# A change to a kernel

A Trainium2 kernel in Tile for eight cores. Each change is traced through the code before it is run; then its result is given, and at the end why.

## The inputs

From the reference program:

~~~python
D_MODEL = 1024
BATCH = 1
SEQ = 256
DEPTH = 2
D_MIX = D_MODEL
SB_WIDTH = D_MIX // 2
CONV_WIDTH = D_MIX - SB_WIDTH
SB_HEAD_DIM = 64
SB_HEADS = SB_WIDTH // SB_HEAD_DIM
CONV_K = 3
Q_BLOCK = 128
D_FF = 7 * D_MODEL // 2
N_EXPERTS = 8
TOP_K = 2
D_PLE = 256
N_DENSE = (DEPTH + 1) // 2
N_MOE = DEPTH // 2
D_IN_PROJ = 3 * SB_WIDTH + 3 * CONV_WIDTH
EPS = 1e-6
kernel_name = "hybrid_stickbreak_shortconv_moe_ple"
_drawn_inputs = setup_float32
def setup_float32(seed: int = 0) -> dict:
    key = jax.random.key(0)
    ks = jax.random.split(key, 24)
    def nrm(k, shape, scale):
        return jax.random.normal(k, shape, jnp.float32) * scale
    def gain(k, shape):
        return 1.0 + 0.02 * jax.random.normal(k, shape, jnp.float32)
    return {
        "x": nrm(ks[0], (BATCH, SEQ, D_MODEL), 1.0),
        "p": nrm(ks[1], (DEPTH, BATCH, SEQ, D_PLE), 1.0),
        "mix_norm_g": gain(ks[2], (DEPTH, D_MODEL)),
        "w_in": nrm(ks[3], (DEPTH, D_MODEL, D_IN_PROJ), D_MODEL ** -0.5),
        "q_norm_g": gain(ks[4], (DEPTH, SB_HEAD_DIM)),
        "k_norm_g": gain(ks[5], (DEPTH, SB_HEAD_DIM)),
        "conv_w": nrm(ks[6], (DEPTH, CONV_K, CONV_WIDTH), CONV_K ** -0.5),
        "conv_b": nrm(ks[7], (DEPTH, CONV_WIDTH), 0.02),
        "attn_out_g": gain(ks[8], (DEPTH, SB_WIDTH)),
        "conv_out_g": gain(ks[9], (DEPTH, CONV_WIDTH)),
        "w_o": nrm(ks[10], (DEPTH, D_MIX, D_MODEL), D_MIX ** -0.5),
        "ffn_norm_g": gain(ks[11], (DEPTH, D_MODEL)),
        "dense_w1": nrm(ks[12], (N_DENSE, D_MODEL, D_FF), D_MODEL ** -0.5),
        "dense_w3": nrm(ks[13], (N_DENSE, D_MODEL, D_FF), D_MODEL ** -0.5),
        "dense_w2": nrm(ks[14], (N_DENSE, D_FF, D_MODEL), D_FF ** -0.5),
        "router_w": nrm(ks[15], (N_MOE, D_MODEL, N_EXPERTS), D_MODEL ** -0.5),
        "moe_w1": nrm(ks[16], (N_MOE, N_EXPERTS, D_MODEL, D_FF), D_MODEL ** -0.5),
        "moe_w3": nrm(ks[17], (N_MOE, N_EXPERTS, D_MODEL, D_FF), D_MODEL ** -0.5),
        "moe_w2": nrm(ks[18], (N_MOE, N_EXPERTS, D_FF, D_MODEL), D_FF ** -0.5),
        "ple_norm_g": gain(ks[19], (DEPTH, D_MODEL)),
        "ple_gate_w": nrm(ks[20], (DEPTH, D_MODEL, D_MODEL), D_MODEL ** -0.5),
        "ple_proj_w": nrm(ks[21], (DEPTH, D_PLE, D_MODEL), D_PLE ** -0.5),
    }
def setup_float32(seed=0):
    import zlib
    import numpy as np
    out = dict(_drawn_inputs(seed))
    spreads = {}
    factors = {'q_norm_g': 3.925,
     'k_norm_g': 7.594,
     'attn_out_g': 2.98,
     'conv_out_g': 2.71,
     'ple_norm_g': 29.512,
     'ffn_norm_g': 3.111}
    for name, (base, spread) in spreads.items():
        noise = np.random.default_rng([zlib.crc32(name.encode()), seed]).standard_normal(out[name].shape)
        drawn = base * np.exp(spread * noise) if base else spread * noise
        out[name] = __import__('jax').numpy.asarray(drawn.astype(out[name].dtype))
    for name, factor in factors.items():
        out[name] = (out[name] * factor).astype(out[name].dtype)
    return out
def setup_inputs():
    return {k: jnp.asarray(v).astype(jnp.bfloat16) for k, v in setup_float32(0).items()}
~~~

## The kernel

This version passes the check below. Parts that the changes do not touch are left out, as marked.

~~~python
from concourse import mybir
import concourse.bass as bass
AX = ("core_a", "core_b", "hbm")
BF = mybir.dt.bfloat16
F16 = mybir.dt.float16
F32 = mybir.dt.float32
U32 = mybir.dt.uint32
AF = mybir.ActivationFunctionType
# ... lines 9 to 15 stand in the diff
        "conv_w": (None, None, AX),
        "conv_b": (None, AX),
        "dense_w1": (None, None, AX),
        "dense_w3": (None, None, AX),
        "dense_w2": (None, AX, None),
        "router_w": (None, AX, None),
        "moe_w1": (None, AX, None, None),
# ... lines 23 to 27 left out
def kernel(tc, ins, outs):
    nc = tc.nc
    V, S, T, P = nc.vector, nc.scalar, nc.tensor, nc.gpsimd
    from contextlib import ExitStack
    with ExitStack() as es:
        cst = es.enter_context(tc.sbuf_pool(name="cst", bufs=1))
        tmp = es.enter_context(tc.sbuf_pool(name="tmp", bufs=1))
        ring = es.enter_context(tc.sbuf_pool(name="ring", bufs=NR))
        early_es = ExitStack()
        early = early_es.enter_context(tc.sbuf_pool(name="early", bufs=1))
        psp = es.enter_context(tc.psum_pool(name="psp", bufs=2))
        def pA(shape=(128, 512), dt=F32):
            return psp.tile(list(shape), dt, name="pA")
        def pB(shape=(128, 512), dt=F32):
            return psp.tile(list(shape), dt, name="pB")
        def pS(shape=(128, 512), dt=F32):
            return psp.tile(list(shape), dt, name="pS")
        def pW(shape=(128, 512), dt=F32):
            return psp.tile(list(shape), dt, name="pW")
        SYNC = mybir.DependencyInfo(mybir.DependencyClass.Sync, mybir.DependencyReason.DATA)
        NOSYNC = mybir.DependencyInfo(mybir.DependencyClass.NoSync, mybir.DependencyReason.DATA)
        def table(name, after=()):
            t = S.preload_act_table_set(name)
            for a in after:
                tc.add_manual_dep(t.ins, a.ins.name, NOSYNC, reason="table")
            es.enter_context(tc.issue_after(t.ins))
        ET = mybir.EngineType
        es.enter_context(tc.manual_schedule(engines={ET.PE, ET.Activation, ET.DVE}))
        table("natural_log_exp_and_others")
        mxd = cst.tile([128, 2, 8, 128], F16, name="mxd")
        h1d = cst.tile([128, 2, 8, 128], F16, name="h1d")
        ffd = cst.tile([128, 2, 8, 128], F16, name="ffd")
# ... lines 60 to 71 stand in the diff
        semi = [0]
        def exchange(dst, src, **kw):
            s = cc.sems[semi[0]]
            semi[0] += 1
            inc = cc.remote_dma_broadcast_einops(dst, src, remote_sem=s, **kw)
            cc.wait_inc(s, inc, acquire=[dst])
        def allgather(dst, src):
            exchange(dst, src, repeat="R p f -> S p R f")
        def alltoall(dst, src):
            exchange(dst, src, rearrange="R p S f -> S p R f")
        pend = []
        mark_t = cst.tile([128, 1], F32, name="mark_t")
        def window(n):
            if not n:
                return
            trig = cc.last_trigger
            m = P.memset(mark_t[:], 0.0)
            tc.add_manual_dep(m.ins, trig.ins.name, NOSYNC, reason="window")
            for _ in range(n):
                if pend:
                    i = pend.pop(0)()
                    tc.add_manual_dep(i.ins, m.ins.name, SYNC, reason="window")
        pid_v = nc.vector.partition_id()
        G = cst.tile([72, 128], BF, name="G")
        V.memset(G[:], 0.0)
        xt = early.tile([128, 2, 1024], BF, name="xt")
        xr = ins["x"][0].rearrange("(b p) d -> p b d", p=128)
        L = nc.sync.dma_start
        D2 = P.dma_start
        L(out=xt[:, 0, :], in_=xr[:, 0, :])
# ... lines 102 to 108 stand in the diff
                (lambda slot=slot, seg=seg: L(out=win[l][:, :, slot, :], in_=v[:, :, seg, bass.ds(pid_sp * 64, 64)]))
                for slot, seg in ((0, 0), (1, 3), (2, 1), (3, 4), (4, 2), (5, 5))
            ]
        for f in win_loads(0):
            f()
        xo = early.tile([128, 2, 128], BF, name="xo")
        L(out=xo[:], in_=xr[:, :, bass.ds(pid_sp * 128, 128)])
        D2(out=G[64:66, 0:64], in_=ins["q_norm_g"][:, :])
        D2(out=G[66:68, 0:64], in_=ins["k_norm_g"][:, :])
        D2(out=G[64:70, 64:128], in_=ins["conv_w"].rearrange("l i c -> (l i) c"))
        D2(out=G[70:72, 64:128], in_=ins["conv_b"][:, :])
        D2(out=G[48:64, 0:64], in_=ins["attn_out_g"].rearrange("l (r p) -> (l r) p", p=64))
# ... lines 121 to 128 stand in the diff
                lambda: L(out=wo[l][64:128], in_=ins["w_o"][l, 512:1024].rearrange("(r p) n -> p r n", p=64)),
            ]
        def gw_loads(l):
            return [lambda: L(out=gw[l][:], in_=ins["ple_gate_w"][l].rearrange("(j p) n -> p j n", p=128))]
        for f in wo_loads(0):
            f()
        dw1 = ring.tile([128, 4096], BF, name="wk")
        dw3 = ring.tile([128, 4096], BF, name="wk")
        dw2 = ring.tile([128, 4096], BF, name="wk")
        w1v = dw1[:, 0:3584].rearrange("p (j f) -> p j f", j=8)
        w3v = dw3[:, 0:3584].rearrange("p (j f) -> p j f", j=8)
        w2v = dw2[0:112].rearrange("p (k n) -> p k n", k=4)
        for t, nm in ((w1v, "dense_w1"), (w3v, "dense_w3")):
            v = ins[nm][0].rearrange("(j p) f -> p j f", p=128)
            for hh in range(2):
                L(out=t[:, hh * 4 : hh * 4 + 4], in_=v[:, hh * 4 : hh * 4 + 4])
        v = ins["dense_w2"][0].rearrange("(k p) n -> p k n", p=112)
        L(out=w2v[:, 0:2], in_=v[:, 0:2])
# ... lines 147 to 154 stand in the diff
            return [
# ... lines 156 to 168 stand in the diff
                    i = ins[nm][0, 0, g * 512 : g * 512 + 512].rearrange("(k p) n -> p k n", p=128)[:, hh * 2 : hh * 2 + 2]
                else:
                    o = t[:].rearrange("p (j f) -> p j f", j=8)[:, hh * 4 : hh * 4 + 4]
                    i = ins[nm][0, 0].rearrange("(j p) f -> p j f", p=128)[:, hh * 4 : hh * 4 + 4, g * 512 : g * 512 + 512]
                return L(out=o, in_=i)
            return go
        pend += [moe_load(nm, g, hh) for g in range(7) for nm in ("moe_w1", "moe_w3", "moe_w2") for hh in range(2)]
        d = cst.tile([128, 128], F32, name="d")
        P.iota(d[:], [[1, 128]], base=0, channel_multiplier=-1, allow_small_or_imprecise_dtypes=True)
        idb = cst.tile([128, 128], BF, name="idb")
        V.tensor_scalar(out=idb[:], in0=d[:], scalar1=0.0, scalar2=None, op0=ALU.is_equal)
        onb = cst.tile([128, 128], BF, name="onb")
        V.memset(onb[:], 1.0)
        epsc = cst.tile([128, 1], F32, name="epsc")
        V.memset(epsc[:], EPS)
# ... lines 184 to 189 stand in the diff
        xT = early.tile([128, 2, 8, 128], F16, name="xT")
        sqx = tmp.tile([128, 2, 8, 128], BF, name="sq")
        for b in range(2):
            for h in range(2):
                hs = slice(h * 4, h * 4 + 4)
                ps = (pA if b == 0 else pB)((128, 4, 128), BF)
                for j in range(h * 4, h * 4 + 4):
# ... lines 197 to 202 stand in the diff
        P.tensor_scalar(out=idf[:], in0=d[:], scalar1=0.0, scalar2=None, op0=ALU.is_equal)
        trin = cst.tile([128, 128], F32, name="trin")
        P.tensor_scalar(out=trin[:], in0=d[:], scalar1=0.0, scalar2=-1.0, op0=ALU.is_le, op1=ALU.mult)
        ngm = cst.tile([128, 2, 128], BF, name="ngm")
        P.memset(ngm[:, 0], 0.0)
        P.tensor_scalar(out=ngm[:, 1], in0=d[:], scalar1=0.0, scalar2=-1e30, op0=ALU.is_le, op1=ALU.mult)
        tris = cst.tile([128, 128], BF, name="tris")
        P.tensor_scalar(out=tris[:], in0=d[:], scalar1=0.0, scalar2=None, op0=ALU.is_gt)
        ng32 = cst.tile([128, 128], F32, name="ng32")
        P.memset(ng32[:], -1.0)
        obd = cst.tile([128, 128], BF, name="obd")
# ... lines 214 to 230 stand in the diff
        def scale_win(l, js):
            for j in js:
                w = win[l][:, j].rearrange("p s n -> p (s n)")
                V.tensor_scalar(out=w.bitcast(F16), in0=w, scalar1=GT[:, l * 8 + j : l * 8 + j + 1], scalar2=None, op0=ALU.mult)
        def squares(src, b):
            sq = sqt[0]
            V.tensor_tensor(out=sq[:, b, 0:3], in0=src[:, b, 0:3], in1=src[:, b, 0:3], op=ALU.mult)
            S.activation(sq[:, b, 5:8], src[:, b, 5:8], AF.Square)
            V.tensor_tensor(out=sq[:, b, 3:5], in0=src[:, b, 3:5], in1=src[:, b, 3:5], op=ALU.mult)
        sqt = [None]
        def new_sq():
            sqt[0] = tmp.tile([128, 2, 8, 128], BF, name="sq")
            return sqt[0]
        JS = (0, 1, 2, 5, 6, 7, 3, 4)
        def warm(n, ps=None):
            if ps is None:
                ps = pW((128, 128))
            for _ in range(n):
                T.matmul(ps[:, 0:128], onb[:], onb[:], start=True, stop=True)
        def colsum(ps, sq, b, ones):
            for i, j in enumerate(JS):
                T.matmul(ps, ones, sq[:, b, j], start=(i == 0), stop=(i == 7))
        def rsq(out, in_, scale, lnt=None):
            t = out if lnt is None else lnt
# ... lines 255 to 267 stand in the diff
        lo = slice(0, 64)
        def mix(l, hT, sq, hooks):
            w = win[l]
            for b in range(2):
                if sq is None:
                    sq = new_sq()
                if l:
                    squares(hT, b)
            def hook(name):
                for f in hooks.get(name, ()):
                    f()
# ... lines 279 to 281 left out
            pq = [pA((128, 2, 128)) for b in range(2)]
            ssq = [pS((128, 128)) for b in range(2)]
            scr = pW((128, 128))
            p3 = pW((128, 2, 128))
            sqk, v1, lnr, r, r2, pk, rq, qn, kn, z, aa, nn, ww = ([None, None] for _ in range(13))
            def proj(b, m):
# ... lines 288 to 331 stand in the diff
                    for m in range(2):
# ... lines 333 to 391 stand in the diff
            V.tensor_tensor(out=pay[hi], in0=t3, in1=p3[hi], op=ALU.mult)
            attend(0)
            allgather(mxd[:, 0], pay[:, 0])
            warm(6, scr)
            attend(1)
            allgather(mxd[:, 1], pay[:, 1])
            hook("end")
            warm(24, scr)
        def wo_stage(l, hooks):
            sq = new_sq()
# ... lines 402 to 410 stand in the diff
                f()
            for b in range(2):
                colsum(s[b][:], sq, b, obd[:])
                rsq(r[:, b], s[b][:], 1.0 / 512, lnt[:, b])
            warm(10, scr)
            for b in range(2):
                for h in range(2):
                    V.tensor_tensor(out=ms[:, b, h * 4 : h * 4 + 4], in0=mxd[:, b, h * 4 : h * 4 + 4], in1=r[:, b].unsqueeze(1).broadcast_to([128, 4, 128]), op=ALU.mult)
                for j in range(8):
                    T.matmul(o[b][:], wo[l][:, j, :].bitcast(F16), ms[:, b, j], start=(j == 0), stop=(j == 7))
            return o
        def ffn0(hooks):
            hT = h1d
            sq = new_sq()
            for b in range(2):
                squares(hT, b)
# ... lines 427 to 466 stand in the diff
                S.copy(pay[:, b, 4:8], o[b * 2 + 1][:])
                alltoall(ffd[:, b], pay[:, b])
        def ple_pT(l):
            ps = pS((128, 2, 2, 128), BF)
# ... lines 471 to 480 stand in the diff
            ps = pS((128, 2, 128))
# ... lines 482 to 487 stand in the diff
            sqx,
            {
                "gains": [gains],
                "dve_a": [lambda: scale_rows(wo[0], 48, range(4))],
                "pe_a": [],
# ... lines 493 to 499 stand in the diff
            V.tensor_tensor(out=pay[:, b], in0=o[b][:], in1=hres[0][:, b], op=ALU.add)
            allgather(h1d[:, b], pay[:, b])
        scale_rows(w3v, 16, range(5, 8))
        h1 = cst.tile([128, 2, 128], F32, name="h1r")
        hx = hres[0]
        oo = o
# ... lines 506 to 525 stand in the diff
                T.matmul(ps[b][:], idh[:], ffd[:, b, j], start=(j == 0), stop=(j == 7))
            V.tensor_tensor(out=pay[:, b], in0=ps[b][:], in1=h1[:, b], op=ALU.add)
# ... lines 528 to 534 stand in the diff
        ssq = pS((128, 2, 128))
        for b in range(2):
            squares(h2d, b)
        for b in range(2):
# ... lines 539 to 545 stand in the diff
        V.tensor_tensor(out=sg[:], in0=g[:], in1=r[:], op=ALU.mult)
# ... lines 547 to 563 stand in the diff
        hg = tmp.tile([128, 2, 128], F32, name="hg")
        hs = tmp.tile([128, 2, 128], F32, name="hs")
        pay = tmp.tile([128, 2, 80], F32, name="tpay")
        P.memset(pay[:, :, 73:80], 0.0)
        for b in range(2):
            V.tensor_scalar(out=hg[:, b], in0=h1[:, b], scalar1=gown[:], scalar2=None, op0=ALU.mult)
            S.activation(hs[:, b], h1[:, b], AF.Square)
            ps = pS((128, 137))
            T.transpose(ps[:, 0:128], hg[:, b], idf[:])
            T.matmul(ps[:, 128:136], hg[:, b], rw32[:], start=True, stop=True)
            T.matmul(ps[:, 136:137], hs[:, b], on32[:, 0:1], start=True, stop=True)
# ... lines 575 to 594 stand in the diff
        V.tensor_reduce(out=red[:], in_=tkd[:, :, :, 64:73].rearrange("p b r e -> p b e r"), axis=mybir.AxisListType.X, op=ALU.add)
        rt = small([128, 2], "rt")
        rsq(rt[:], red[:, :, 8], 1.0 / 1024)
        mxv = small([128, 2, 8], "mxv")
        mxi = small([128, 2, 8], "mxi", U32)
        for b in range(2):
# ... lines 601 to 607 left out
        V.tensor_tensor(out=o1[:], in0=io, in1=mif[:, :, 0:1].broadcast_to([128, 2, 8]), op=ALU.is_equal)
        o2 = small([128, 2, 8], "o2")
        V.tensor_tensor(out=o2[:], in0=io, in1=mif[:, :, 1:2].broadcast_to([128, 2, 8]), op=ALU.is_equal)
        mkb = small([128, 2, 8], "mkb", BF)
        V.tensor_tensor(out=mkb[:], in0=o1[:], in1=o2[:], op=ALU.add)
        sr = small([128, 2, 8], "sr")
        V.tensor_tensor(out=sr[:], in0=mkb[:], in1=rt[:].unsqueeze(2).broadcast_to([128, 2, 8]), op=ALU.mult)
        ps = pS((128, 2, 8))
        T.matmul(ps[:, 0], tris[:], mkb[:, 0], start=True, stop=True)
        T.matmul(ps[:, 1], tris[:], mkb[:, 1], start=True, stop=False)
        T.matmul(ps[:, 1], onb[:], mkb[:, 0], start=False, stop=True)
# ... lines 619 to 623 left out
        sel = late.tile([128, 2, C], F16, name="sel")
# ... lines 625 to 627 left out
        V.tensor_tensor(out=g2[:, :, 1], in0=mxv[:, :, 1], in1=mxv[:, :, 0], op=ALU.subtract)
        V.tensor_tensor(out=g2[:, :, 1], in0=g2[:, :, 1], in1=rt[:], op=ALU.mult)
        ex = S.activation(g2[:, :, 1], g2[:, :, 1], AF.Exp)
        table("silu_and_others", [ex])
        den = small([128, 2], "den")
        V.tensor_scalar(out=den[:], in0=g2[:, :, 1], scalar1=1.0, scalar2=None, op0=ALU.add)
        V.reciprocal(g2[:, :, 0], den[:])
        V.tensor_tensor(out=g2[:, :, 1], in0=g2[:, :, 1], in1=g2[:, :, 0], op=ALU.mult)
        V.tensor_tensor(out=o1[:], in0=o1[:], in1=g2[:, :, 0:1].broadcast_to([128, 2, 8]), op=ALU.mult)
        V.tensor_tensor(out=o2[:], in0=o2[:], in1=g2[:, :, 1:2].broadcast_to([128, 2, 8]), op=ALU.mult)
        cmb = small([128, 2, 8], "cmb")
        V.tensor_tensor(out=cmb[:], in0=o1[:], in1=o2[:], op=ALU.add)
# ... lines 640 to 649 left out
        A = late.tile([128, 28, C], F16, name="A")
        yo = [pW((128, 4, C)), pW((128, 4, C))]
        cm = late.tile([128, 8, 2, C], F16, name="cm")
        combT = late.tile([128, 8, 2, 128], F16, name="combT")
        def down(g):
            w2 = mw["moe_w2", g][:].rearrange("p (k n) -> p k n", k=4)
# ... lines 656 to 658 left out
        for g in range(7):
            y = [pA((128, 4, C)), pB((128, 4, C))]
            for yi, nm in ((0, "moe_w1"), (1, "moe_w3")):
                w = mw[nm, g][:].rearrange("p (j f) -> p j f", j=8)
                for f in range(4):
                    for j in range(8):
                        T.matmul(y[yi][:, f], w[:, j, f * 128 : f * 128 + 128], X[:, j], start=(j == 0), stop=(j == 7))
            sl = late.tile([128, 4, C], F16, name="sl", bufs=2)
            last = S.activation(sl[:], y[0][:], AF.Silu)
            V.tensor_tensor(out=A[:, g * 4 : g * 4 + 4], in0=y[1][:], in1=sl[:], op=ALU.mult)
            if g:
                down(g - 1)
            if g == 1:
                for e in range(8):
                    for b in range(2):
                        V.tensor_scalar(out=cm[:, e, b], in0=ioc[:], scalar1=pos[:, b, e : e + 1], scalar2=cmb[:, b, e : e + 1], op0=ALU.is_equal, op1=ALU.mult)
                scale_rows(gw[1], 40)
            if g in (3, 4):
                ps = pS((128, 4, 2, 128), F16)
                for e in range(4):
                    for b in range(2):
# ... lines 680 to 686 stand in the diff
        yp = late.tile([128, 8, 128], F16, name="yp")
        for hh in range(2):
            ps = pA((128, 4, 128), F16)
            for m in range(4):
                T.transpose(ps[0:C, m], yc[:, hh * 4 + m], idh[:])
            (V.tensor_copy if hh == 0 else S.copy)(yp[0:C, hh * 4 : hh * 4 + 4], ps[0:C])
        alltoall(yyd[0:C], yp[0:C])
        warm(16)
        ps = [pA((128, 128)) for b in range(2)]
        pay = tmp.tile([128, 2, 128], F16, name="hpay")
        for b in range(2):
            for e in range(8):
                T.matmul(ps[b][:], yyd[0:C, e], combT[0:C, e, b], start=(e == 0), stop=(e == 7))
            V.tensor_tensor(out=pay[:, b], in0=ps[b][:], in1=h1[:, b], op=ALU.add)
            allgather(h2d[:, b], pay[:, b])
        ps = pB((128, 2, 128))
        h2t = late.tile([128, 2, 128], F32, name="h2t")
        for b in range(2):
            for e in range(8):
                T.matmul(ps[:, b], combT[0:C, e, b], yyd[0:C, e], start=(e == 0), stop=(e == 7))
        V.tensor_tensor(out=h2t[:], in0=ps[:], in1=h1t[:], op=ALU.add)
        warm(6)
        sq = new_sq()
        g = pA((128, 2, 128))
        ssq = pS((128, 2))
        r = small([128, 2], "rt")
        sg = tmp.tile([128, 2, 128], F32, name="sgp")
        opay = tmp.tile([128, 2, 128], BF, name="opay")
        for b in range(2):
            squares(h2d, b)
        for b in range(2):
            for j in range(8):
# ... lines 719 to 728 stand in the diff
        for b in range(2):
            V.tensor_tensor(out=opay[:, b], in0=sg[:, b], in1=h2t[:, b], op=ALU.add)
            allgather(oud[:, b], opay[:, b])
            L(out=outs[0][0, b * 128 : b * 128 + 128, :], in_=oud[:, b].rearrange("p r n -> p (r n)"))
~~~

## The check

Each version is built for the chip and then run in the instruction-level simulator with its race detector on. The run must end, and the outputs must be finite and agree with the reference within bounds. A version can fail by a data race, a semaphore race, a deadlock, NaN or inf, wrong values, a read of memory that it has not written, or a refusal by the build. The simulator fills memory that was never written with NaN and refuses most reads of bytes that still belong to an earlier tile. Tile gives a tile its slot at its first write; tiles of one tag take their slots in the order in which the code first writes them, while other ready work may be reordered; a deadlock over slots is found when the kernel is built.

## Change 1, to the kernel above

~~~diff
--- before.py
+++ after.py
@@ -9,7 +9,8 @@
 ALU = mybir.AluOpType
 EPS = 1e-6
 C = 96
-NR = 11
+NR = 12
+NL = 5
 def input_shard_spec():
     return {
         "w_o": (None, None, AX),
@@ -60,12 +61,12 @@
         h2d = cst.tile([128, 2, 8, 128], F16, name="h2d")
         h3d = h1d
         tkd = cst.tile([128, 2, 8, 80], F32, name="tkd")
-        yyd = cst.tile([128, 8, 128], F16, name="yyd")
-        oud = cst.tile([128, 2, 8, 128], BF, name="oud")
+        yyd = ffd[:, 0]
+        oud = mxd[:].bitcast(BF)
         cc = es.enter_context(
             tc.collective(
                 replica_groups=[list(range(8))],
-                shared_outs=[t[:] for t in (mxd, h1d, ffd, h2d, tkd, yyd, oud)],
+                shared_outs=[t[:] for t in (mxd, h1d, ffd, h2d, tkd)],
                 sems=20,
             )
         )
@@ -102,7 +103,7 @@
         L(out=xt[:, 1, :], in_=xr[:, 1, :])
         pid_sp = nc.sync.partition_id()
         nc.scalar.dma_start(out=G[0:16, :], in_=ins["mix_norm_g"].rearrange("l (j p) -> (l j) p", p=128))
-        win = [cst.tile([128, 8, 6, 64], BF, name=f"win{l}") for l in range(2)]
+        win = [early.tile([128, 8, 6, 64], BF, name=f"win{l}") for l in range(2)]
         def win_loads(l):
             v = ins["w_in"][l].rearrange("(j p) (s n) -> p j s n", p=128, s=6)
             return [
@@ -121,8 +122,8 @@
         D2(out=G[48:64, 64:128], in_=ins["conv_out_g"].rearrange("l (r p) -> (l r) p", p=64))
         D2(out=G[16:32, :], in_=ins["ffn_norm_g"].rearrange("l (j p) -> (l j) p", p=128))
         D2(out=G[32:48, :], in_=ins["ple_norm_g"].rearrange("l (j p) -> (l j) p", p=128))
-        wo = [cst.tile([128, 8, 128], BF, name=f"wo{l}") for l in range(2)]
-        gw = [cst.tile([128, 8, 128], BF, name=f"gw{l}") for l in range(2)]
+        wo = [early.tile([128, 8, 128], BF, name=f"wo{l}") for l in range(2)]
+        gw = [(cst if l else early).tile([128, 8, 128], BF, name=f"gw{l}") for l in range(2)]
         def wo_loads(l):
             return [
                 lambda: L(out=wo[l][0:64], in_=ins["w_o"][l, 0:512].rearrange("(r p) n -> p r n", p=64)),
@@ -147,8 +148,8 @@
         for f in win_loads(1)[0:3]:
             f()
         pend.append(lambda: L(out=w2v[:, 2:4], in_=v[:, 2:4]))
-        pw = cst.tile([128, 2, 2, 128], BF, name="pw")
-        pt = cst.tile([128, 2, 2, 256], BF, name="pt")
+        pw = early.tile([128, 2, 2, 128], BF, name="pw")
+        pt = early.tile([128, 2, 2, 256], BF, name="pt")
         rw = cst.tile([128, 8], BF, name="rw")
         pend += gw_loads(0)
         def p_loads(l):
@@ -156,13 +157,15 @@
                 lambda: L(out=pw[:, l], in_=ins["ple_proj_w"][l].rearrange("(k p) n -> p k n", p=128)),
                 lambda: L(out=pt[:, l], in_=ins["p"][l, 0].rearrange("(b p) d -> p b d", p=128)),
             ]
-        pend += p_loads(0) + win_loads(1)[3:6]
-        pend += wo_loads(1) + [lambda: L(out=rw[:], in_=ins["router_w"][0])] + p_loads(1) + gw_loads(1)
+        pend += p_loads(0) + p_loads(1) + win_loads(1)[3:6]
+        pend += wo_loads(1) + [lambda: L(out=rw[:], in_=ins["router_w"][0])] + gw_loads(1)
         mw = {}
+        late2 = []
         def moe_load(nm, g, hh):
             def go():
                 if hh == 0:
-                    mw[nm, g] = ring.tile([128, 4096], BF, name="wk")
+                    k = len(mw)
+                    mw[nm, g] = (late2[0] if NR <= k < NR + NL else ring).tile([128, 4096], BF, name="wk")
                 t = mw[nm, g]
                 if nm == "moe_w2":
                     o = t[:].rearrange("p (k n) -> p k n", k=4)[:, hh * 2 : hh * 2 + 2]
@@ -184,6 +187,9 @@
         on32 = cst.tile([128, 64], F32, name="on32")
         V.memset(on32[:], 1.0)
         GT = cst.tile([128, 72], F32, name="GT")
+        warm0 = pW((128, 128))
+        for _ in range(14):
+            T.matmul(warm0[:], onb[:], onb[:], start=True, stop=True)
         gps0 = pS((128, 16), BF)
         T.transpose(gps0[:], G[0:16, :], idb[0:16, 0:16])
         V.tensor_copy(GT[:, 0:16], gps0[:])
@@ -197,6 +203,8 @@
                     T.transpose(ps[:, j % 4], xt[:, b, j * 128 : j * 128 + 128], idb[:])
                 V.tensor_tensor(out=xT[:, b, hs], in0=ps[:], in1=GT[:, h * 4 : h * 4 + 4].unsqueeze(2).broadcast_to([128, 4, 128]), op=ALU.mult)
                 S.activation(sqx[:, b, hs], ps[:], AF.Square)
+        for _ in range(8):
+            T.matmul(warm0[:], onb[:], onb[:], start=True, stop=True)
         idh = cst.tile([128, 128], F16, name="idh")
         P.tensor_scalar(out=idh[:], in0=d[:], scalar1=0.0, scalar2=None, op0=ALU.is_equal)
         idf = cst.tile([128, 128], F32, name="idf")
@@ -214,17 +222,20 @@
         P.memset(obd[:], 0.0)
         P.memset(obd[0:64, 0:64], 1.0)
         P.memset(obd[64:128, 64:128], 1.0)
+        mhalf = cst.tile([128, 2], F32, name="mhalf")
+        P.memset(mhalf[:], -0.5)
         io8 = cst.tile([128, 8], F32, name="io8")
         P.iota(io8[:], [[1, 8]], base=0, channel_multiplier=0, allow_small_or_imprecise_dtypes=True)
         ioc = cst.tile([128, C], F16, name="ioc")
         P.iota(ioc[:], [[1, C]], base=0, channel_multiplier=0, allow_small_or_imprecise_dtypes=True)
         gown = cst.tile([128, 1], F32, name="gown")
         def gains():
-            gps = pS((128, 72), BF)
+            gps = pB((128, 72), BF)
             T.transpose(gps[:], G[:], idb[0:72, 0:72])
             V.tensor_copy(GT[:, 16:72], gps[:, 16:72])
             V.tensor_scalar(out=GT[0:64, 64:66], in0=GT[0:64, 64:66], scalar1=0.125, scalar2=None, op0=ALU.mult)
             V.tensor_copy(gown[:], GT[:, bass.ds(pid_v + 24, 1)])
+            V.tensor_scalar(out=GT[:, 40:48], in0=GT[:, 40:48], scalar1=16.0, scalar2=None, op0=ALU.mult)
         def scale_rows(t3, col, js=range(8)):
             for j in js:
                 V.tensor_scalar(out=t3[:, j].bitcast(F16), in0=t3[:, j], scalar1=GT[:, col + j : col + j + 1], scalar2=None, op0=ALU.mult)
@@ -255,13 +266,13 @@
             S.activation(t, in_, AF.Ln, bias=epsc[0 : out.shape[0]], scale=scale)
             return S.activation(out, t, AF.Exp, scale=-0.5)
         hres = [None]
-        hres[0] = cst.tile([128, 2, 128], F32, name="hresx")
+        hres[0] = early.tile([128, 2, 128], F32, name="hresx")
         def own_x():
             ps = pS((128, 2, 128), BF)
             for b in range(2):
                 T.transpose(ps[:, b], xo[:, b], idb[:])
             S.copy(hres[0][:], ps[:])
-        cu = [cst.tile([128, 2 + 256], F32, name=f"cu{l}") for l in range(2)]
+        cu = [early.tile([128, 2 + 256], F32, name=f"cu{l}") for l in range(2)]
         for l in range(2):
             P.memset(cu[l][:, 0:2], 0.0)
         hi = slice(64, 128)
@@ -288,44 +299,46 @@
                 for j in range(8):
                     T.matmul(pq[b][:, m], W(m, j), hT[:, b, j], start=(j == 0), stop=(j == 7))
                 if m:
-                    sqk[b] = tmp.tile([64, 2, 128], F32, name=f"sqk{b}")
+                    sqk[b] = early.tile([64, 2, 128], F32, name=f"sqk{b}")
                     S.activation(sqk[b][:], pq[b][lo], AF.Square)
             def sums(b):
                 colsum(ssq[b][:], sq, b, onb[:])
-                v1[b] = tmp.tile([64, 128], F32, name=f"v1{b}")
+                v1[b] = early.tile([64, 128], F32, name=f"v1{b}")
                 V.tensor_scalar(out=v1[b][:], in0=ssq[b][lo], scalar1=EPS / 1024, scalar2=EPS * EPS, op0=ALU.mult, op1=ALU.add)
             def qk_sums(b):
                 pk[b] = pB((64, 2, 128))
                 T.matmul(pk[b][:], on32[lo, :], sqk[b][:], start=True, stop=True)
-                rq[b] = tmp.tile([64, 2, 128], F32, name=f"rq{b}")
+                rq[b] = early.tile([64, 2, 128], F32, name=f"rq{b}")
                 V.scalar_tensor_tensor(out=rq[b][:], in0=pk[b][:], scalar=1.0 / 64, in1=v1[b][:].unsqueeze(1).broadcast_to([64, 2, 128]), op0=ALU.mult, op1=ALU.add)
                 rsq(rq[b][:], rq[b][:], 1.0)
             def proj3(b):
                 for j in range(8):
                     T.matmul(p3[:, b], W(2, j), hT[:, b, j], start=(j == 0), stop=(j == 7))
             def token_r(b):
-                lnr[b] = tmp.tile([128, 128], F32, name=f"lnr{b}")
+                lnr[b] = early.tile([128, 128], F32, name=f"lnr{b}")
                 S.activation(lnr[b][:], ssq[b][:], AF.Ln, bias=epsc[:], scale=1.0 / 1024)
                 S.activation(r[:, b], lnr[b][:], AF.Exp, scale=-0.5)
                 S.activation(r2[hi, b], lnr[b][hi], AF.Exp, scale=-1.0)
             def qk(b):
-                kn[b] = tmp.tile([64, 128], F32, name=f"kn{b}")
+                kn[b] = early.tile([64, 128], F32, name=f"kn{b}")
                 V.scalar_tensor_tensor(out=kn[b][:], in0=pq[b][lo, 1], scalar=GT[lo, 66 + l : 67 + l], in1=rq[b][:, 1], op0=ALU.mult, op1=ALU.mult)
-                qn[b] = tmp.tile([64, 128], F32, name=f"qn{b}")
+                qn[b] = early.tile([64, 128], F32, name=f"qn{b}")
                 V.scalar_tensor_tensor(out=qn[b][:], in0=pq[b][lo, 0], scalar=GT[lo, 64 + l : 65 + l], in1=rq[b][:, 0], op0=ALU.mult, op1=ALU.mult)
                 z[b] = pB((128, 2, 128))
                 T.matmul(z[b][:, 0 : b + 1], idb[:], ngm[:, 1 - b : 2], start=True, stop=False)
                 for kb in range(b + 1):
                     T.matmul(z[b][:, kb], kn[kb][:], qn[b][:], start=False, stop=(kb == b))
-            r = tmp.tile([128, 2, 128], F32, name="r")
-            r2 = tmp.tile([128, 2, 128], F32, name="r2")
+            r = early.tile([128, 2, 128], F32, name="r")
+            r2 = early.tile([128, 2, 128], F32, name="r2")
             if l == 0:
-                for m in range(2):
-                    for b in range(2):
-                        proj(b, m)
+                for b in range(2):
+                    proj(b, 0)
+                sums(0)
+                for b in range(2):
+                    proj(b, 1)
+                sums(1)
                 hook("gains")
                 for b in range(2):
-                    sums(b)
                     qk_sums(b)
             else:
                 for b in range(2):
@@ -333,59 +346,63 @@
                         proj(b, m)
                     sums(b)
                     qk_sums(b)
-            token_r(0)
+            for b in range(2):
+                lnr[b] = early.tile([128, 128], F32, name=f"lnr{b}")
+                aa[b] = early.tile([128, 2, 128], F32, name=f"aa{b}")
+            S.activation(lnr[0][:], ssq[0][:], AF.Ln, bias=epsc[:], scale=1.0 / 1024)
             proj3(0)
             qk(0)
             hook("dve_a")
-            token_r(1)
             proj3(1)
             qk(1)
-            hook("pe_a")
-            for b in range(2):
-                aa[b] = tmp.tile([128, 2, 128], F32, name=f"aa{b}")
+            S.activation(r[:, 0], lnr[0][:], AF.Exp, scale=-0.5)
             S.activation(aa[0][:, 0], z[0][:, 0], AF.Abs)
+            S.activation(r2[hi, 0], lnr[0][hi], AF.Exp, scale=-1.0)
             S.activation(aa[0][:, 0], aa[0][:, 0], AF.Exp, scale=-1.0)
+            S.activation(lnr[1][:], ssq[1][:], AF.Ln, bias=epsc[:], scale=1.0 / 1024)
             S.activation(aa[0][:, 0], aa[0][:, 0], AF.Ln, bias=1.0)
             S.activation(aa[1][:], z[1][:], AF.Abs)
+            S.activation(r[:, 1], lnr[1][:], AF.Exp, scale=-0.5)
             S.activation(aa[1][:], aa[1][:], AF.Exp, scale=-1.0)
+            S.activation(r2[hi, 1], lnr[1][hi], AF.Exp, scale=-1.0)
             S.activation(aa[1][:], aa[1][:], AF.Ln, bias=1.0)
-            vT = tmp.tile([64, 2, 128], F16, name="vT")
-            V.tensor_tensor(out=vT[:], in0=p3[lo], in1=r[lo], op=ALU.mult)
-            pv = pS((128, 2, 64), F16)
-            for b in range(2):
-                T.transpose(pv[:, b], vT[:, b], idh[lo, lo])
-            warm(10, scr)
-            ur = tmp.tile([128, 2, 128], F32, name="ur")
-            for b in range(2):
-                V.tensor_tensor(out=ur[hi, b], in0=pq[b][hi, 0], in1=r2[hi, b], op=ALU.mult)
-            for b in range(2):
-                V.tensor_tensor(out=cu[l][hi, 2 + b * 128 : 130 + b * 128], in0=pq[b][hi, 1], in1=ur[hi, b], op=ALU.mult)
-            vt = tmp.tile([128, 2, 64], F16, name="vt")
-            V.tensor_copy(vt[:], pv[:])
-            tt = tmp.tile([128, 256], F32, name="tt")
-            cw = 64 + 3 * l
             def soft(b):
                 nk = b + 1
-                nn[b] = tmp.tile([128, 2, 128], F32, name=f"nn{b}")
+                nn[b] = early.tile([128, 2, 128], F32, name=f"nn{b}")
                 V.scalar_tensor_tensor(out=nn[b][:, 0:nk], in0=z[b][:, 0:nk], scalar=0.0, in1=aa[b][:, 0:nk], op0=ALU.max, op1=ALU.add)
                 if b:
                     T.matmul(z[b][:, 0:2], trin[:], nn[b][:], start=False, stop=False, skip_group_check=True)
                     T.matmul(z[b][:, 0], ng32[:], nn[b][:, 1], start=False, stop=True, skip_group_check=True)
                 else:
                     T.matmul(z[b][:, 0], trin[:], nn[b][:, 0], start=False, stop=True, skip_group_check=True)
-                ww[b] = tmp.tile([128, 2, 128], F16, name=f"ww{b}")
+                ww[b] = early.tile([128, 2, 128], F16, name=f"ww{b}")
                 S.activation(ww[b][:, 0:nk], z[b][:, 0:nk], AF.Exp)
-            pay = tmp.tile([128, 2, 128], F16, name="mpay")
+            warm(6, scr)
+            soft(0)
+            vT = early.tile([64, 2, 128], F16, name="vT")
+            V.tensor_tensor(out=vT[:], in0=p3[lo], in1=r[lo], op=ALU.mult)
+            pv = pS((128, 2, 64), F16)
+            for b in range(2):
+                T.transpose(pv[:, b], vT[:, b], idh[lo, lo])
+            warm(5, scr)
+            ur = early.tile([128, 2, 128], F32, name="ur")
+            for b in range(2):
+                V.tensor_tensor(out=ur[hi, b], in0=pq[b][hi, 0], in1=r2[hi, b], op=ALU.mult)
+            for b in range(2):
+                V.tensor_tensor(out=cu[l][hi, 2 + b * 128 : 130 + b * 128], in0=pq[b][hi, 1], in1=ur[hi, b], op=ALU.mult)
+            vt = early.tile([128, 2, 64], F16, name="vt")
+            V.tensor_copy(vt[:], pv[:])
+            tt = early.tile([128, 256], F32, name="tt")
+            cw = 64 + 3 * l
+            pay = early.tile([128, 2, 128], F16, name="mpay")
             av = pS((128, 2, 128))
             def attend(b):
                 for kb in range(b + 1):
                     T.matmul(av[0:64, b], vt[:, kb], ww[b][:, kb], start=(kb == 0), stop=(kb == b))
                 S.copy(pay[lo, b], av[0:64, b])
-            soft(0)
             V.tensor_scalar(out=tt[hi], in0=cu[l][hi, 2:258], scalar1=GT[hi, cw + 2 : cw + 3], scalar2=GT[hi, 70 + l : 71 + l], op0=ALU.mult, op1=ALU.add)
+            soft(1)
             V.scalar_tensor_tensor(out=tt[hi], in0=cu[l][hi, 1:257], scalar=GT[hi, cw + 1 : cw + 2], in1=tt[hi], op0=ALU.mult, op1=ALU.add)
-            warm(8, scr)
-            soft(1)
             V.scalar_tensor_tensor(out=tt[hi], in0=cu[l][hi, 0:256], scalar=GT[hi, cw : cw + 1], in1=tt[hi], op0=ALU.mult, op1=ALU.add)
             t3 = tt[hi].rearrange("p (b n) -> p b n", b=2)
             V.tensor_tensor(out=t3, in0=t3, in1=r[hi], op=ALU.mult)
@@ -402,9 +419,9 @@
             s = [pS((128, 128)) for b in range(2)]
             o = [pA((128, 128)) for b in range(2)]
             scr = pW((128, 128))
-            r = tmp.tile([128, 2, 128], F16, name="rm")
-            lnt = tmp.tile([128, 2, 128], F32, name="lnm")
-            ms = tmp.tile([128, 2, 8, 128], F16, name="big")
+            r = early.tile([128, 2, 128], F16, name="rm")
+            lnt = early.tile([128, 2, 128], F32, name="lnm")
+            ms = early.tile([128, 2, 8, 128], F16, name="big")
             for b in range(2):
                 squares(mxd, b)
             for f in hooks:
@@ -427,40 +444,55 @@
             for f in hooks.get("start", ()):
                 f()
             ssq = pS((128, 2, 128))
-            r = tmp.tile([128, 2, 128], F32, name="rf")
+            r = early.tile([128, 2, 128], F32, name="rf")
             a = early.tile([128, 4, 2, 128], F16, name="a0")
             o = [pW((128, 4, 128)), pW((128, 4, 128)), pB((128, 4, 128)), pB((128, 4, 128))]
-            pay = tmp.tile([128, 2, 8, 128], F16, name="big")
+            pay = early.tile([128, 2, 8, 128], F16, name="big")
             def second(k, b):
                 for m in range(8):
                     T.matmul(o[b * 2 + m // 4][:, m % 4], w2v[:, k, m * 128 : m * 128 + 128], a[0:112, k, b], start=(k == 0 and m % 4 == 0), stop=(k == 3), skip_group_check=True)
-            def first(f):
-                y = pA((128, 2, 2, 128))
-                for b in range(2):
-                    for yi, w in ((0, w1v), (1, w3v)):
-                        for j in range(8):
-                            T.matmul(y[0:112, yi, b], w[:, j, f * 112 : f * 112 + 112].bitcast(F16), hT[:, b, j], start=(j == 0), stop=(j == 7))
-                return y
-            for f in range(4):
-                y = first(f)
-                if f == 0:
-                    for b in range(2):
-                        colsum(ssq[:, b], sq, b, onb[:])
-                    ex = rsq(r[:], ssq[:], 1.0 / 1024)
-                    table("silu_and_others", [ex])
+            def first(f, y, b):
+                for yi, w in ((0, w1v), (1, w3v)):
+                    for j in range(8):
+                        T.matmul(y[0:112, yi, b], w[:, j, f * 112 : f * 112 + 112].bitcast(F16), hT[:, b, j], start=(j == 0), stop=(j == 7))
+            last = []
+            def act(f, y):
                 u1 = early.tile([128, 2, 128], F32, name="u1", bufs=2)
                 V.tensor_tensor(out=u1[0:112], in0=y[0:112, 0], in1=r[0:112], op=ALU.mult)
                 sg = early.tile([128, 2, 128], F32, name="sg", bufs=2)
-                last = S.activation(sg[0:112], u1[0:112], AF.Silu)
+                last[:] = [S.activation(sg[0:112], u1[0:112], AF.Silu)]
                 u3 = early.tile([128, 2, 128], F32, name="u3", bufs=2)
                 V.tensor_tensor(out=u3[0:112], in0=y[0:112, 1], in1=r[0:112], op=ALU.mult)
                 V.tensor_tensor(out=a[0:112, f], in0=u3[0:112], in1=sg[0:112], op=ALU.mult)
-                if f:
-                    for b in range(2):
-                        second(f - 1, b)
                 for g in hooks.get(f, ()):
                     g()
-            table("natural_log_exp_and_others", [last])
+            y0 = pA((128, 2, 2, 128))
+            first(0, y0, 0)
+            colsum(ssq[:, 0], sq, 0, onb[:])
+            first(0, y0, 1)
+            colsum(ssq[:, 1], sq, 1, onb[:])
+            ex = rsq(r[:], ssq[:], 1.0 / 1024)
+            table("silu_and_others", [ex])
+            y1 = pA((128, 2, 2, 128))
+            for b in range(2):
+                first(1, y1, b)
+            act(0, y0)
+            y2 = pA((128, 2, 2, 128))
+            for b in range(2):
+                first(2, y2, b)
+            act(1, y1)
+            for b in range(2):
+                second(0, b)
+            y3 = pA((128, 2, 2, 128))
+            for b in range(2):
+                first(3, y3, b)
+            act(2, y2)
+            for b in range(2):
+                second(1, b)
+            act(3, y3)
+            for b in range(2):
+                second(2, b)
+            table("natural_log_exp_and_others", last)
             for b in range(2):
                 second(3, b)
                 V.tensor_copy(pay[:, b, 0:4], o[b * 2][:])
@@ -471,10 +503,10 @@
             for b in range(2):
                 for k in range(2):
                     T.transpose(ps[:, k, b], pt[:, l, b, k * 128 : k * 128 + 128], idb[:])
-            pT = tmp.tile([128, 2, 2, 128], BF, name="pT")
+            pT = early.tile([128, 2, 2, 128], BF, name="pT")
             V.tensor_copy(pT[:], ps[:])
             return pT
-        pp0 = cst.tile([128, 2, 128], F32, name="pp0")
+        pp0 = early.tile([128, 2, 128], F32, name="pp0")
         pp1 = cst.tile([128, 2, 128], F32, name="pp1")
         def ple_proj0():
             pT = ple_pT(0)
@@ -482,6 +514,13 @@
             for k in range(2):
                 T.matmul(ps[:], pw[:, 0, k], pT[:, k], start=(k == 0), stop=(k == 1))
             V.tensor_scalar(out=pp0[:], in0=ps[:], scalar1=0.5, scalar2=None, op0=ALU.mult)
+        def ple_proj1():
+            pT = ple_pT(1)
+            ps = pS((128, 2, 128))
+            for b in range(2):
+                for k in range(2):
+                    T.matmul(ps[:, b], pT[:, k, b], pw[:, 1, k], start=(k == 0), stop=(k == 1))
+            V.tensor_scalar(out=pp1[:], in0=ps[:], scalar1=0.5, scalar2=None, op0=ALU.mult)
         mix(
             0,
             xT,
@@ -493,7 +532,7 @@
                 "end": [own_x, lambda: scale_rows(wo[0], 48, range(4, 8)), lambda: scale_rows(w1v, 16)],
             },
         )
-        window(8)
+        window(6)
         o = wo_stage(0, [lambda: scale_rows(w3v, 16, range(5))])
         pay = tmp.tile([128, 2, 128], F16, name="hpay")
         for b in range(2):
@@ -506,20 +545,19 @@
         def h1_add():
             for b in range(2):
                 V.tensor_tensor(out=h1[:, b], in0=oo[b][:], in1=hx[:, b], op=ALU.add)
-        window(11)
+        window(15)
         warm(24)
         ffn0(
             {
                 "start": [h1_add],
                 0: [lambda: scale_rows(gw[0], 32)],
-                1: [ple_proj0, lambda: scale_win(1, range(2))],
-                2: [lambda: scale_win(1, range(2, 8))],
+                1: [ple_proj0, ple_proj1],
+                2: [lambda: scale_win(1, range(8))],
             }
         )
-        window(1)
         warm(20)
         ps = [pS((128, 128)) for b in range(2)]
-        h2 = cst.tile([128, 2, 128], F32, name="h2r")
+        h2 = early.tile([128, 2, 128], F32, name="h2r")
         pay = tmp.tile([128, 2, 128], F16, name="hpay")
         for b in range(2):
             for j in range(8):
@@ -528,7 +566,7 @@
             allgather(h2d[:, b], pay[:, b])
         for b in range(2):
             V.tensor_tensor(out=h2[:, b], in0=ps[b][:], in1=h1[:, b], op=ALU.add)
-        window(4)
+        window(3)
         warm(16)
         sq = new_sq()
         g = pA((128, 2, 128))
@@ -539,7 +577,7 @@
             for j in range(8):
                 T.matmul(g[:, b], gw[0][:, j].bitcast(F16), h2d[:, b, j], start=(j == 0), stop=(j == 7))
             colsum(ssq[:, b], sq, b, onb[:])
-        r = tmp.tile([128, 2, 128], F32, name="rf")
+        r = early.tile([128, 2, 128], F32, name="rf")
         ex = rsq(r[:], ssq[:], 1.0 / 1024)
         table("silu_and_others", [ex])
         sg = tmp.tile([128, 2, 128], F32, name="sgp")
@@ -547,17 +585,17 @@
         th = S.activation(sg[:], sg[:], AF.Tanh, scale=0.5)
         table("natural_log_exp_and_others", [th])
         V.scalar_tensor_tensor(out=sg[:], in0=sg[:], scalar=1.0, in1=pp0[:], op0=ALU.add, op1=ALU.mult)
-        h3 = cst.tile([128, 2, 128], F32, name="h3r")
+        h3 = early.tile([128, 2, 128], F32, name="h3r")
         pay = tmp.tile([128, 2, 128], F16, name="hpay")
         for b in range(2):
             V.tensor_tensor(out=pay[:, b], in0=sg[:, b], in1=h2[:, b], op=ALU.add)
             allgather(h3d[:, b], pay[:, b])
         V.tensor_tensor(out=h3[:], in0=sg[:], in1=h2[:], op=ALU.add)
-        window(8)
-        warm(50)
+        window(7)
+        warm(76)
         rw32 = cst.tile([128, 8], F32, name="rw32")
         mix(1, h3d, None, {"end": [lambda: scale_rows(wo[1], 56), lambda: V.tensor_copy(rw32[:], rw[:])]})
-        window(4)
+        window(3)
         o = wo_stage(1, [])
         for b in range(2):
             V.tensor_tensor(out=h1[:, b], in0=o[b][:], in1=h3[:, b], op=ALU.add)
@@ -575,20 +613,15 @@
             S.copy(pay[:, b, 0:64].bitcast(F16), ps[:, 0:128])
             S.copy(pay[:, b, 64:73], ps[:, 128:137])
             allgather(tkd[:, b], pay[:, b])
+        early_es.close()
+        late = es.enter_context(tc.sbuf_pool(name="late", bufs=1, reuse_waits="tile"))
+        late2.append(es.enter_context(tc.sbuf_pool(name="late2", bufs=NL, reuse_waits="tile")))
         window(60)
         ps = pA((128, 2, 128))
         for b in range(2):
             T.transpose(ps[:, b], h1[:, b], idf[:])
         h1t = cst.tile([128, 2, 128], F32, name="h1t")
         V.tensor_copy(h1t[:], ps[:])
-        pT = ple_pT(1)
-        ps = pS((128, 2, 128))
-        for b in range(2):
-            for k in range(2):
-                T.matmul(ps[:, b], pT[:, k, b], pw[:, 1, k], start=(k == 0), stop=(k == 1))
-        V.tensor_scalar(out=pp1[:], in0=ps[:], scalar1=0.5, scalar2=None, op0=ALU.mult)
-        early_es.close()
-        late = es.enter_context(tc.sbuf_pool(name="late", bufs=1, reuse_waits="tile"))
         def small(shape, name, dt=F32):
             return tmp.tile(list(shape), dt, name=name)
         red = small([128, 2, 9], "red")
@@ -680,7 +713,6 @@
                         T.transpose(ps[0:C, e, b], cm[:, g * 4 - 12 + e, b], idh[:])
                 V.tensor_copy(combT[0:C, g * 4 - 12 : g * 4 - 8], ps[0:C])
         down(6)
-        table("natural_log_exp_and_others", [last])
         yc = late.tile([128, 8, C], F16, name="yc")
         V.tensor_copy(yc[:, 0:4], yo[0][:])
         S.copy(yc[:, 4:8], yo[1][:])
@@ -719,10 +751,9 @@
                 T.matmul(g[:, b], h2d[:, b, j], gw[1][:, j].bitcast(F16), start=(j == 0), stop=(j == 7))
             for i, j in enumerate(JS):
                 T.matmul(ssq[:, b : b + 1], sq[:, b, j], onb[:, 0:1], start=(i == 0), stop=(i == 7))
-        ex = rsq(r[:], ssq[:], 1.0 / 1024)
-        table("silu_and_others", [ex])
+        V.tensor_scalar(out=r[:], in0=ssq[:], scalar1=1024 * EPS, scalar2=None, op0=ALU.add)
         rh = small([128, 2], "rh")
-        V.tensor_scalar(out=rh[:], in0=r[:], scalar1=0.5, scalar2=None, op0=ALU.mult)
+        P.tensor_tensor(out=rh[:], in0=r[:], in1=mhalf[:], op=ALU.pow)
         for b in range(2):
             S.activation(sg[:, b], g[:, b], AF.Tanh, scale=rh[:, b : b + 1])
             V.scalar_tensor_tensor(out=sg[:, b], in0=sg[:, b], scalar=1.0, in1=pp1[:, b], op0=ALU.add, op1=ALU.mult)
~~~

### Trace

1. The diff, in order.
- NR goes from 11 to 12, and NL = 5 is new.
- `yyd` becomes `ffd[:, 0]` and `oud` becomes `mxd[:].bitcast(BF)`; `shared_outs` shrinks to five tiles.
- `win`, `wo`, `gw[0]`, `pw`, `pt`, `hresx`, `cu`, `pp0`, `h2r`, `h3r` and most mix, wo and ffn scratch move to `early`.
- The `pend` order and the window counts change. Weight tiles 12 to 16 come from `late2`.
- `warm0` (pW) is new.
- `gains` takes pB instead of pS and multiplies GT[:, 40:48] by 16. `mhalf` is new.
- The mix body is reordered: `sums` comes earlier, the `token_r` calls are split up, and `soft(0)` comes earlier.
- ffn0 is pipelined by hand over y0 to y3. `ple_proj1` moves into it.
- `early` closes before `window(60)`.
- The last table switches go, and the final rsqrt becomes a `pow` on GpSimd.

2. Pend counts. Ahead of the expert loads stand w2v 1, gw0 1, p 4, win1 3, wo1 2, rw 1 and gw1 1, which is 13. `window(6)` pops w2v, gw0 and the four p loads. `window(15)` pops the other 7 and 8 expert loads. So gw0, pt, pw, win[1] and w2v[:, 2:4] are all issued in the code before ffn0 reads them. `scale_win(1, range(8))`, `ple_proj0` and `ple_proj1` read loaded bytes. wo[1], rw and gw[1] are also loaded by then. No read of unwritten data arises here.

3. Ring slots. dw1, dw3 and dw2 are ring allocations 0 to 2.
- After `window(15)`: 8 expert loads, k = 0..3. After `window(3)`: 11 loads, k up to 5. After `window(7)`: 18 loads, k = 0..8, which fills all 12 slots.
- After the next `window(3)`: 21 loads. k = 9 takes dw1's slot and k = 10 takes dw3's; both are last read in `first(3, y3, b)`, long before.
- `window(60)`: k = 11 takes dw2's slot, and k = 12..16 go to `late2[0]`, already appended. k = 17 is ring allocation 15, slot 3, held by k = 0.
- k = 17..20 wait for k = 0, 1, 3 and 4, which are w1 and w3 of g = 0 and w1 and w3 of g = 1. Tile 17 is w2 of g = 5, so each wait is on earlier PE work. `late2[0]` is not indexed before it exists, since k reaches only 10. No cycle.

4. Does anything use `early` after the close? After `early_es.close()` come h1 and h1t (cst), `gw[1]` (cst by `cst if l else early`), pp1 (cst), `new_sq` (tmp), and the sgp, opay and hpay tiles (tmp). mix, wo_stage, ffn0 and ple_pT are all called before it. No stale name remains. `mpay` and `big` are now in `early` and are sources of remote DMAs, so `late` must wait for those sends. The same tags are rewritten within their pool under Tile's release, which depends on all accessors. Each peer's use of that data also precedes the tkd exchange on which the later work depends.

5. Space, in bytes per partition, from printed tiles.
- cst: five shared tiles 21504; gw1 2048; pp1, h1r and h1t 3072; G, GT, masks and small ones about 5056; about 31680.
- tmp: sq 4096, sgp, hg and hs 3072, tpay 640, hpay and opay 1024, smalls about 800; about 9632.
- ring: 12 × 8192 = 98304.
- early: xt 4096, win 12288, wo 4096, gw0 2048, xo 512, xT 4096, pw 1024, pt 2048, hresx 1024, cu 2112 make 33344. Mix scratch brings it to 52032. rm, lnm, big and rf add 6656, a0 2048, u1/sg/u3 6144, pT, pp0, h2r and h3r 4096: 70976.
- Sum about 210592, against about 208 KiB (224 KiB less the 16 KiB descriptor scratch, as the Trainium skill's SBUF page gives it). It fits by about 2.2 KB. Left-out lines could hold a small tile.
- In place of `early`, late2 takes 40960 and the printed late tiles about 20.6 KB, below 70976.

6. Aliases across cores. A peer writes `yyd` into ffd only after receiving tkd from every core. This core's tkd payload follows from h1, h3d, h2d and the matmuls that read `ffd[:, b, j]`. `oud` is written over mxd after the yyd and h2d exchanges. The last mxd reads, `squares(mxd, b)` and the `ms` multiply of wo_stage(1), feed o, h1 and tkd. Each reader lies on the chain of data and semaphores, so both overwrites are ordered. yyd has the old shape [128, 8, 128] F16, and BF has F16's width. Only partitions 0:C are read, as written.

7. PSUM in mix 0. pB order: gains' gps, pk0, pk1, z0, z1. pk1 needs gps read by the two GT copies, traced before; z0 needs pk0 read by rq0; z1 needs pk1 read by rq1. pS: ssq0, ssq1, pv, av. pv needs v1 and lnr[0] Ln done on ssq[0]; av needs lnr[1] Ln. Both Ln calls stand before pv in the code. pW: warm0, p3, then scr at its first write; warm0 has no later use. Each waits only on earlier work.

8. Could the new mix order lock up? PE issues z0, p3, z1, then soft(0)'s trin matmul, which waits for DVE nn0 and so for ACT's Ln of aa0. ACT before that needs z0 and ssq[1], both earlier on PE. Abs of z1 needs z1, also earlier. DVE's `vT` needs r[:, 1], which ACT makes without later DVE work. `soft(1)` follows aa[1]. The "pe_a" hook is dropped, but its list was empty. token_r's six ACT calls all reappear inline, two Ln, two r, two r2, so r and r2 are written before `vT` and `ur`.

9. ffn0. y0 and y1 take the two pA slots after wo_stage's o, whose last reader `h1_add` runs in "start". y2 needs `act(0, y0)` and y3 needs `act(1, y1)`; each is printed before the first write. second(0..3) each follow their act, so a[:, k] exists; `start` only at k = 0 and m % 4 == 0 clears each bank once, before any other column of that bank is written. The colsums go to another bank. r is produced before act(0). The silu table stands after rsq and the log table after the last Silu; the hooks between put no other function on ACT. In the ple hooks, pS alternates, and pT with one buffer is rewritten after its matmuls. `last[:]` fills the list before `table(..., last)`.

10. Final gate. Old: rh = 0.5·(ssq/1024 + EPS)^-0.5 = 16·(ssq + 1024·EPS)^-0.5. New: the 16 sits in GT[:, 40:48], which are the ple gains of layer 1 used in `scale_rows(gw[1], 40)`, and r = ssq + 1024·EPS to the power -0.5. These are equal. Gains near 472 times weights near 0.03 to 0.15 stay far inside F16. DVE reads ssq from PSUM; GpSimd reads only r and mhalf, both SBUF and [128, 2] F32, so its ban on PSUM is kept. mhalf is memset before. The Trainium skill does not say whether `pow` is accepted in a GpSimd tensor_tensor. Tanh runs under silu_and_others, as the first gate's did; the remaining ACT work is Square, copy and Tanh.

11. Weighing. No step reached a failure. The riskiest new access is the remote write of `oud` over mxd, closed by the chain of step 6 from the `ms` reads through tkd. The remaining doubts are the margin of about 2.2 KB of step 5, `pow` on GpSimd, and the release of remote sources when `late2` takes over `early`. The forecast is a pass.

Verdict before the run: it passes the check (chance of passing: 81 in 100).

### Result

The version passed the check.

## Why change 1 passed

A near version deadlocked:

~~~text
concourse.bass_interp.DeadlockException: Deadlock detected!
Tile pS_331 (needed by I-332, InstMatmult from kernel.py::234) is waiting for a slot of tag 'pS' (without tag= or offset=, a tile's tag is its name) of pool 'psp' (bufs=2); all of that tag's slots are held by pS_269, pS_270.
If the tiles on a line above must be live at the same time, raise bufs= for their tag or give some of them another tag.
Core 0, ins I-333, InstTensorCopy from kernel.py::235 deadlocked waiting for instruction I-332, InstMatmult from kernel.py::234 to complete in instruction I-333
[cut]
~~~

From that version to this one:

~~~diff
--- before.py
+++ after.py
@@ -231,5 +231,5 @@
         gown = cst.tile([128, 1], F32, name="gown")
         def gains():
-            gps = pS((128, 72), BF)
+            gps = pB((128, 72), BF)
             T.transpose(gps[:], G[:], idb[0:72, 0:72])
             V.tensor_copy(GT[:, 16:72], gps[:, 16:72])
~~~

The place that could most easily have broken is the slot of `gps` in `gains`. Tag pS has two slots (`bufs=2`). The new order for `l == 0` runs `sums(0)` and `sums(1)` before `hook("gains")`, so both `ssq` tiles have been written when `T.transpose(gps[:], ...)` comes. Their last readers are the ACT calls `S.activation(lnr[...], ssq[...], AF.Ln, ...)`. Those follow `qk_sums`, whose `rsq` needs the `pk` matmul, and PE issues that matmul after the transpose. PE, ACT and DVE run under `manual_schedule`, so a third pS tile there closes a cycle.

The near version had `gps = pS((128, 72), BF)`. Its message reports pS_331, needed by I-332, waiting while pS_269 and pS_270 hold all slots. Counted from the hunk's header, line 234 is `T.transpose(gps[:], ...)`, so pS_331 is `gps`. The two holders are the `ssq` tiles, the only pS tiles written by then whose readers are still to come. I-333, the copy on line 235, then waits for I-332. The passing line `gps = pB((128, 72), BF)` moves the tile to a tag whose slots free in time: after `gps` come `pk0`, `pk1`, `z0` and `z1`, and each waits only for a reader that can already run. Before the change `gains` ran ahead of `sums`, so pS served there.

The deciding rule, a tag's slot waiting for release, comes from the message; the order comes from the code.

The trace in hindsight. The forecast was right. Step 7 decided it by walking pB and pS separately, though step 11 ranked the `oud` overwrite as riskiest and step 7 did not say why pS would have locked.

Step 7 is false in "gps read by the two GT copies": one copy reads `gps`, `V.tensor_copy(GT[:, 16:72], gps[:, 16:72])`. Step 5 is false in "the printed late tiles about 20.6 KB": sel, A, cm, combT, two sl, yc, yp and h2t make 19072 bytes. Its parts add up to its total of about 210592.

Step 6 passes through left-out lines that form X, and step 10 left `pow` on GpSimd open. The pass settles for this check the space margin, the acceptance of `pow` and the reuse of `early`; for the chip all three are not run.

To carry over. When a change moves writes of a two-slot PSUM tag ahead of a hook, list which tiles of that tag are live when the hook first writes its own. Then check that their last readers do not stand behind the hook on a manually scheduled engine.
